# A change to a kernel

A Trainium2 kernel in Tile. Each change is traced through the code before it is run; then its result is given, and at the end why.

## The inputs

From the reference program:

~~~python
D_MODEL = 1024
BATCH = 1
SEQ = 256
DEPTH = 2
N_MIXERS = 3
D_FF = 2816
N_SUB = 3
EPS = 1e-6
A_HEADS = 8
A_DK = D_MODEL // A_HEADS
A_DV = D_MODEL // A_HEADS
A_CHUNK = 64
B_HEADS = 8
B_DH = D_MODEL // (2 * B_HEADS)
B_ROT = B_DH // 4
ROPE_THETA = 500000.0
Q_BLOCK = 128
C_WIDTH = 3
N_A = (DEPTH + 2) // N_MIXERS
N_B = (DEPTH + 1) // N_MIXERS
N_C = DEPTH // N_MIXERS
HEAD_DIM = 64
NSA_HEADS = 8
NSA_KV_GROUPS = 2
NSA_HPG = NSA_HEADS // NSA_KV_GROUPS
NSA_WIDTH = NSA_HEADS * HEAD_DIM
KV_WIDTH = NSA_KV_GROUPS * HEAD_DIM
CMP_BLOCK = 32
CMP_STRIDE = 16
CMP_HIDDEN = 128
SEL_BLOCK = 64
SEL_TOPK = 16
WINDOW = 512
GM_GROUPS = 8
GM_CHUNK = 128
GM_WIDTH = GM_GROUPS * HEAD_DIM
N_BRANCH = 2
ROPE_THETA_2 = 10000.0
NEG = -1e30
FORCE = 1e4
IN_SIZES = [NSA_WIDTH, 6 * KV_WIDTH, 3 * NSA_HEADS, 2 * GM_WIDTH, D_MODEL, D_MODEL]
IN_WIDTH = sum(IN_SIZES)
IN_SPLITS = np.cumsum(IN_SIZES)[:-1].tolist()
_drawn_inputs = setup_inputs
def setup_inputs(seed=0):
    out = dict(first_inputs(seed))
    for name, value in second_inputs(seed + 1).items():
        if name != "x":
            out[name + "_2"] = value
    return out
def setup_inputs(seed=0):
    import zlib
    import numpy as np
    out = dict(_drawn_inputs(seed))
    spreads = {}
    factors = {'a_onorm': 4.339,
     'b_qk_g': 5.111,
     'b_subln': 54.256,
     'cmp_pe_2': 52.242,
     'gm_ln_g_2': 61.268,
     'gm_ln_b_2': 69.567,
     'gm_bs_2': 46.308,
     'cmp_w1_2': 3.975,
     'cmp_w2_2': 3.597,
     'ffn_w_in_2': 3.253,
     'ffn_w_out_2': 3.278}
    for name, (base, spread) in spreads.items():
        noise = np.random.default_rng([zlib.crc32(name.encode()), seed]).standard_normal(out[name].shape)
        drawn = base * np.exp(spread * noise) if base else spread * noise
        out[name] = __import__('jax').numpy.asarray(drawn.astype(out[name].dtype))
    for name, factor in factors.items():
        out[name] = (out[name] * factor).astype(out[name].dtype)
    return out
~~~

## The kernel

This version passes the check below. Parts that the changes do not touch are left out, as marked.

~~~python
import math
from contextlib import ExitStack, contextmanager
import numpy as np
import concourse.bass as bass
import concourse.tile as tile
from concourse import mybir
F32 = mybir.dt.float32
F32R = mybir.dt.float32r
BF16 = mybir.dt.bfloat16
I32 = mybir.dt.int32
AF = mybir.ActivationFunctionType
OP = mybir.AluOpType
AX = mybir.AxisListType
PSUM = bass.MemoryType.PSUM
P = 128
D = 1024
KD = D // P
DFF = 2816
NF = DFF // P
EPS = 1e-6
LAG = 3
HALVES = 8
RAWS = 4
ARAWS = 2
ADA_LATER = 100
ROW_LATER = 15
ROW_STEPS = 2
W_LATER = 15
FFN_TR, QK_TR, HN_TR, MRG_TR, NSA_TR = 2, 1, 3, 2, 2
W5, XS, SG, RING, GF = 4, 4, 2, 5, 5
WARM = 60
ADA_SPAN = {"first": (11, 6), "ffn": (5, 5), "hgrn": (2, 11), "diff": (3, 6), "nsa": (2, 6), "last": (3, 10)}
NSA_PLAN = [(1, "setup"), (2, "spatial_load"), (6, "pick"), (6, "load_w1", 0, 0), (7, "load_w1", 0, 1),
            (8, "load_w1", 1, 0), (8, "load_w1", 1, 1), (9, "hidden", 0, 0), (10, "hidden", 0, 1),
            (12, "hidden", 1, 0), (12, "hidden", 1, 1), (15, "hidden_tr"), (16, "compressed"),
            (18, "compressed_tr"), (12, "spatial", 0), (13, "spatial", 1), (14, "spatial_tr", 0),
            (15, "spatial_tr", 1), (19, "cmp_scores", 0), (22, "cmp_tr", 0), (23, "cmp_out", 0),
            (21, "scores", 0, 0), (25, "weights", 0, 0), (28, "values", 0, 0), (25, "scores", 0, 2),
            (28, "weights", 0, 2), (29, "values", 0, 2), (25, "cmp_scores", 1), (29, "cmp_tr", 1),
            (30, "cmp_out", 1), (29, "scores", 1, 0), (31, "weights", 1, 0), (34, "values", 1, 0),
            (30, "scores", 1, 1), (33, "weights", 1, 1), (34, "values", 1, 1), (34, "scores", 1, 2),
            (36, "weights", 1, 2), (37, "values", 1, 2), (36, "scores", 1, 3), (39, "weights", 1, 3),
            (40, "values", 1, 3)]
HG_LEVELS = (13, 15, 16, 17, 18, 20, 21, 22, 24), (21, 22, 23, 24, 25, 27, 29, 30, 31)
HG_OUT = (24, 26), (31, 33)
DIFF_PLAN = {(0, 0, 0): (10, 13, 19), (0, 1, 0): (12, 16, 21), (0, 1, 2): (13, 15, 21),
             (1, 0, 4): (20, 21, 23), (1, 1, 4): (21, 24, 25), (1, 1, 6): (21, 24, 25)}
def drain(gen):
    for _ in gen:
        pass
def chain_gens(*gens):
    for g in gens:
        yield from g
class Chunk:
    def __init__(self, src, nk, heads=0):
        self.src = src
        self.nk = nk
        self.heads = heads
        self.parts = None
    def hi(self, k):
        return self.parts[k // 2][0][:, k % 2, :]
    def lo(self, k):
        return self.parts[k // 2][1][:, k % 2, :]
class Net:
    def __init__(self, ctx, tc, A):
# ... lines 66 to 68 left out
        self.const = ctx.enter_context(tc.tile_pool(name="const", bufs=1))
        self.keep = ctx.enter_context(tc.tile_pool(name="keep", bufs=1))
        self.rawp = ctx.enter_context(tc.tile_pool(name="raw", bufs=RAWS))
        self.split = ctx.enter_context(tc.tile_pool(name="split", bufs=HALVES))
        self.tmp = ctx.enter_context(tc.tile_pool(name="tmp", bufs=2))
        self.psm = ctx.enter_context(tc.tile_pool(name="psm", bufs=6, space=PSUM))
        self.pst = ctx.enter_context(tc.tile_pool(name="pst", bufs=2, space=PSUM))
# ... lines 76 to 85 left out
        self.now = 0
        self.setup()
    @contextmanager
    def later(self, n):
        p = self.tc.cur_priority
        self.tc.cur_priority = p + n
        yield
        self.tc.cur_priority = self.tc.cur_priority - n
    def t(self, pool, shape, dt=F32, tag=None, bufs=None):
        kw = {} if bufs is None else {"bufs": bufs}
        return pool.tile(shape, dt, tag=tag, name=tag, **kw)
    def bank(self):
        return self.psm.tile([P, 512], F32, tag="mm", name="mm")
    def tbank(self):
        return self.pst.tile([P, 512], F32, tag="tr", name="tr")
    def setup(self):
        nc, A = self.nc, self.A
        k = self.keep
        self.x = self.t(k, [P, 2, D], tag="x")
        self.hT = self.t(k, [P, KD, 2, 2, P], F32R, tag="hT")
        self.S = self.t(k, [P, D], tag="S")
# ... lines 107 to 110 left out
        for i, k in enumerate((3, 7)):
            nc.vector.tensor_copy(self.cs_rows[:, i, :], self.cs[0][:, k:k + 1].to_broadcast([P, P]))
        self.ident = self.t(self.const, [P, P], tag="ident")
        nc.scalar.dma_start(self.ident, A["ident"])
        cm = self.t(self.tmp, [P, P], tag="xs", bufs=XS)
        nc.scalar.dma_start(cm, A["cmask"])
        self.cmask = self.t(self.const, [P, P], BF16, tag="cmaskb")
        nc.vector.tensor_copy(self.cmask, cm)
        self.identb = self.t(self.const, [P, P], BF16, tag="identb")
        nc.vector.tensor_copy(self.identb, self.ident)
        onesf = self.onesf = self.t(self.const, [P, P], tag="onesf")
        nc.vector.memset(onesf, 1.0)
# ... lines 123 to 129 left out
    def condition(self, name):
        nc = self.nc
        c = self.t(self.const, [P, KD], tag=name)
        with nc.allow_non_contiguous_dma("column layout of one small vector"):
            nc.sync.dma_start(c, self.A[name][0].rearrange("(k p) -> p k", p=P))
        cs = self.t(self.const, [P, KD], tag=f"{name}s")
        nc.scalar.activation(cs, c, AF.Silu)
        self.cs.append(cs)
    def add_w(self, src, nk, heads=0):
        c = Chunk(src, nk, heads)
        self.queue.append(("w", c))
        self.chunks.append(c)
        return len(self.chunks) - 1
    def raw(self):
        return self.rawp.tile([P, 2, 512], F32, tag="raw", name="raw")
    def araw(self):
        return self.rawp.tile([P, D], F32, tag="araw", name="araw", bufs=ARAWS)
    def add_ada(self, piece):
        self.queue.append(("a", piece))
    def load_chunk(self, it):
        nc = self.nc
        it.parts = []
        for h in range((it.nk + 1) // 2):
# ... lines 153 to 162 left out
            hi = self.split.tile([P, 2, 512], F32R, tag="hi", name="hi")
            lo = self.split.tile([P, 2, 512], F32R, tag="lo", name="lo")
            r = raw[:, :n, :w]
            nc.scalar.activation(hi[:, :n, :w], r, AF.Copy)
            nc.vector.tensor_sub(lo[:, :n, :w], r, hi[:, :n, :w].bitcast(F32))
            it.parts.append((hi, lo))
# ... lines 169 to 184 left out
    def chunk(self, i, T):
        while self.loaded <= i:
            self.load_next()
        return self.chunks[i]
    def ahead(self):
        while self.loaded < len(self.chunks):
            live = self.chunks[min(self.used):self.loaded + 1]
            if sum((c.nk + 1) // 2 for c in live) > HALVES:
                break
            self.load_next()
    def ada_pieces(self, b, l, j, kind):
        st = {"b": b, "l": l, "j": j, "kind": kind}
        return [(st, q) for q in range(4)]
    def ada(self, piece):
# ... lines 199 to 203 left out
        if q == 0:
# ... lines 205 to 208 left out
            nc.sync.dma_start(st["acc"][0:1, :], A["ada_b" + sfx][l:l + 1, col:col + D])
        if q == 2 and kind == 1:
            nc.sync.dma_start(self.S, A["norm_g" + sfx][l, j:j + 1, :].to_broadcast([P, D]))
        acc = st["acc"]
# ... lines 213 to 218 left out
    def accumulate(self):
        raw, k, acc, b, then = self.araws.pop(0)
        with self.later(ADA_LATER):
            self.nc.vector.scalar_tensor_tensor(acc, raw, self.cs[b][:, k:k + 1], acc, op0=OP.mult, op1=OP.add)
        if then is not None:
            self.row_stages.append(then)
# ... lines 225 to 248 left out
    def row_step(self):
        if self.row_stages:
            try:
                next(self.row_stages[0])
            except StopIteration:
                self.row_stages.pop(0)
                self.row_step()
    def need_row(self, kind, phase):
        while self.rows.get(kind) != phase:
            if not self.row_stages:
                self.accumulate()
            else:
                self.row_step()
    def warm(self):
        ps = self.bank()
        with self.later(1000):
            for _ in range(WARM):
                self.nc.tensor.matmul(ps.rearrange("p (a b) -> p a b", a=4), lhsT=self.ones,
                                      rhs=self.ones[:, None, :].to_broadcast([P, 4, P]), start=True, stop=True)
# ... lines 268 to 270 left out
        hs = slice(h * 512, (h + 1) * 512)
# ... lines 272 to 295 left out
        hs = slice(h * 512, (h + 1) * 512)
# ... lines 297 to 306 left out
    def scaled(self, T, h):
        if self.next_phase is not None:
            self.need_row(1, self.next_phase)
        hs = slice(h * 512, (h + 1) * 512)
        self.xs[T, h] = self.t(self.tmp, [P, 512], tag="xs", bufs=XS)
        self.nc.vector.tensor_mul(self.xs[T, h], self.x[:, T, hs], self.S[:, hs])
    def pre(self, T, halves=(0, 1)):
        nc = self.nc
        self.need_row(0, self.next_phase)
        rstd = self.ss[T][:, 3:4]
        for h in halves:
            hs = slice(h * 512, (h + 1) * 512)
            xs = self.xs.pop((T, h))
            nc.vector.scalar_tensor_tensor(xs, xs, rstd, self.sh[:, hs], op0=OP.mult, op1=OP.add)
            ps = self.transpose4(xs)
            self.hT_evac(T, h, ps)
    def split_evac(self, hi, lo, ps, scale=1.0):
        self.nc.scalar.activation(hi, ps, AF.Copy, scale=scale)
        if scale == 1.0:
            self.nc.vector.tensor_sub(lo, ps, hi.bitcast(F32))
        else:
            self.nc.vector.scalar_tensor_tensor(lo, ps, scale, hi.bitcast(F32), op0=OP.mult, op1=OP.subtract)
    def hT_evac(self, T, h, ps, scale=1.0):
        ks = slice(4 * h, 4 * h + 4)
        self.split_evac(self.hT[:, ks, 0, T, :], self.hT[:, ks, 1, T, :], ps.rearrange("p (k t) -> p k t", k=4), scale)
    def transpose4(self, src, n=4):
        ps = self.tbank()
        for k in range(n):
            self.nc.tensor.transpose(ps[:, k * P:(k + 1) * P], src[:, k * P:(k + 1) * P], self.ident)
        return ps
    def residual(self, T, h, y):
        nc = self.nc
        hs = slice(h * 512, (h + 1) * 512)
        t = self.t(self.tmp, [P, 512], tag="xs", bufs=XS)
        self.need_row(2, self.phase)
        nc.vector.tensor_mul(t, y, self.gates[self.phase][:, hs])
        nc.vector.tensor_add(self.x[:, T, hs], self.x[:, T, hs], t)
        self.norm_half(T, h)
        self.scaled(T, h)
# ... lines 346 to 353 left out
        for T, i in order:
# ... lines 355 to 360 left out
    def defer(self, fn, n=0):
        self.pend.append((self.now + n, fn))
    def tick(self):
        self.row_step()
        while True:
            due = [x for x in self.pend if x[0] <= self.now]
            if not due:
                break
            x = min(due, key=lambda x: x[0])
            self.pend.remove(x)
            x[1]()
        self.now += 1
    def mm3(self, ps, c, ks, lhs, T, start, stop):
        nc = self.nc
        w = c.src[-1][1]
        ps = ps[:, :w]
        for i, k in enumerate(range(c.nk)):
            h, l = lhs(ks + k, T)
            hi, lo = c.hi(k), c.lo(k)
            if w != 512:
                hi, lo = hi[:, :w], lo[:, :w]
            nc.tensor.matmul(ps, lhsT=h, rhs=hi, start=start and i == 0, stop=False)
            nc.tensor.matmul(ps, lhsT=h, rhs=lo, start=False, stop=False)
            nc.tensor.matmul(ps, lhsT=l, rhs=hi, start=False, stop=stop and i == c.nk - 1)
    def h_lhs(self, k, T):
        return self.hT[:, k, 0, T, :], self.hT[:, k, 1, T, :]
    def ffn_order(self, first):
        order = [(b, part, kh) for b in range(5) for part in range(2) for kh in range(2)] + [(5, 0, 0), (5, 0, 1)]
        if first:
            order[:8] = [(0, 0, 0), (0, 1, 0), (1, 0, 0), (0, 0, 1), (0, 1, 1), (1, 0, 1), (1, 1, 0), (1, 1, 1)]
        return order
# ... lines 392 to 405 left out
    def ffn(self, ci, after, first):
        nc = self.nc
        with self.tc.tile_pool(name="act", bufs=1) as ap:
            aT = [ap.tile([P, NF, 2, P], F32R, tag=f"aT{s}", name=f"aT{s}") for s in range(2)]
# ... lines 410 to 412 left out
            def finish(T, b, sg, u):
                nc.vector.tensor_mul(sg, sg, u)
                def tr():
                    ps = self.transpose4(sg)
                    self.split_evac(*(aT[s][:, 4 * b:4 * b + 4, T, :] for s in range(2)),
                                    ps.rearrange("p (k t) -> p k t", t=P))
                self.defer(tr, FFN_TR)
            def step(T, c, i):
# ... lines 421 to 428 left out
                if part == 0:
                    sg = st["sg", b] = ap.tile([P, 512], F32, tag="sg", name="sg", bufs=SG)
# ... lines 431 to 433 left out
            def both_halves(out, ps):
                nc.scalar.activation(out, ps[:, 256:512], AF.Copy)
                nc.vector.tensor_add(out, out, ps[:, 0:256])
            gate = {}
            def feature(f, part, ps):
                if part == 0:
                    g = gate[f] = ap.tile([P, 256], F32, tag="gf", name="gf", bufs=GF)
                    both_halves(g, ps)
                    nc.scalar.activation(g, g, AF.Silu)
                    return
                u, g = ap.tile([P, 256], F32, tag="uf", name="uf", bufs=2), gate.pop(f)
                both_halves(u, ps)
                nc.vector.tensor_mul(u, u, g)
                hi, lo = (aT[s][:, f].rearrange("p a b -> p (a b)") for s in range(2))
                nc.scalar.activation(hi, u, AF.Copy)
                nc.vector.tensor_sub(lo, u, hi.bitcast(F32))
            def feature_block(i0):
                ps = [None] * 4
                b = order[i0][0]
# ... lines 453 to 474 left out
            def out_step(T, c, i):
                st = cur[T]
                h, k = divmod(i, 6)
                if k == 0:
                    st["y"] = self.bank()
                self.mm3(st["y"], c, 4 * k, lambda kk, T: tuple(aT[s][:, kk, T, :] for s in range(2)), T, k == 0, k == 5)
                if k == 5:
                    self.residual(T, h, st["y"])
                    if h == 1:
                        after(T)
# ... lines 485 to 488 left out
    def cols_chunks(self, w, cols):
        out = []
        for c in cols:
            for kh in range(2):
                n = min(512, w.shape[1] - c)
                out.append(([(0, n, w[kh * 512:(kh + 1) * 512, c:c + n])], 4))
        return out
    def out_chunks(self, w):
        return [([(0, 512, w[kh * 512:(kh + 1) * 512, h * 512:(h + 1) * 512])], 4) for kh in range(2) for h in range(2)]
    def hgrn_chunks(self, w_in, w_out):
        return self.cols_chunks(w_in, (2048, 1024, 0, 1536, 512, 3072, 3584, 2560)) + self.out_chunks(w_out)
# ... lines 500 to 521 left out
    def token_major(self, ci, post):
        cur = {}
        def step(T, c, i):
            h, kh = divmod(i, 2)
            if kh == 0:
                cur[T] = self.bank()
            self.mm3(cur[T], c, kh * 4, self.h_lhs, T, kh == 0, kh == 1)
            if kh == 1:
                post(T, h, cur[T])
        yield from self.run_pair(ci, 4, step)
    def cols(self, ci, h, post):
        cur = {}
        def step(T, c, i):
            if i == 0:
                cur[T] = self.bank()
            self.mm3(cur[T], c, i * 4, self.h_lhs, T, i == 0, i == 1)
            if i == 1:
                post(T, h, cur[T])
        yield from self.run_pair(ci, 2, step)
    def proj_out(self, ci, after, lhs=None):
        cur = [{}, {}]
        def step(T, c, i):
            kh, h = divmod(i, 2)
            if kh == 0:
                cur[T][h] = self.bank()
            self.mm3(cur[T][h], c, kh * 4, lhs or self.h_lhs, T, kh == 0, kh == 1)
            if kh == 1:
                self.residual(T, h, cur[T][h])
                if h == 1:
                    after(T)
        yield from self.run_pair(ci, 4, step, order=((0, 0), (0, 1), (1, 0), (0, 2), (0, 3), (1, 1), (1, 2), (1, 3)))
    def rsqrt(self, out, ms, mul=None):
        n = ms.shape[-1]
        if mul is None:
            self.nc.gpsimd.tensor_scalar(ms, ms, EPS, None, op0=OP.add)
        else:
            self.nc.gpsimd.tensor_scalar(ms, ms, EPS, mul, op0=OP.add, op1=OP.mult)
        self.nc.gpsimd.tensor_tensor(out, ms, self.mhalf[:, 0:n], op=OP.pow)
# ... lines 560 to 571 left out
        def tr():
            self.split_evac(hi, lo, self.transpose4(ob).rearrange("p (k t) -> p k t", k=4))
            done.add(key)
        self.defer(tr, wait)
    def hgrn(self, ci, onorm, after):
        nc = self.nc
        with self.tc.tile_pool(name="mixa", bufs=1) as mp:
            def t(shape, tag, dt=F32, bufs=1):
                return mp.tile(shape, dt, tag=tag, name=tag, bufs=bufs)
# ... lines 581 to 592 left out
            def post_v(T, hh, ps):
                v[T, hh] = t([P, 512], f"v{T}")
                nc.scalar.activation(v[T, hh], ps, AF.Copy)
            def post_g(T, hh, ps):
                s = sgo[T, hh] = t([P, 512], f"s{T}")
                nc.scalar.activation(s, ps, AF.Silu)
                s4 = s.rearrange("p (a b) -> p a b", a=4)
                nc.vector.tensor_mul(s4, s4, onb[:, None, :].to_broadcast([P, 4, P]))
            def gates(hh):
                psf = yield from self.feature_major(ci + 2 + 4 * hh)
                for i in range(2):
                    nc.scalar.activation(tot[hh][:, 2 * i:2 * i + 2, :], psf[i].rearrange("p (a b) -> p a b", a=2),
                                         AF.Sigmoid)
                nc.vector.tensor_scalar(kH[hh], tot[hh], -1.0, 1.0, op0=OP.mult, op1=OP.add)
                psq = yield from self.feature_major(ci + 4 + 4 * hh)
                for i in range(2):
                    nc.scalar.activation(qG[hh][:, 2 * i:2 * i + 2, :], psq[i].rearrange("p (a b) -> p a b", a=2),
                                         AF.Silu)
                done.add(("g", hh))
# ... lines 612 to 647 left out
            def grow(hh, n):
                if n == 0:
                    nc.vector.tensor_mul(qG[hh], qG[hh], tot[hh])
                    return
                q4, k4, t4 = (a[hh].rearrange("p h (b two n) -> p (h b) two n", two=2, n=n) for a in (qG, kH, tot))
                g = 4 * 256 // (2 * n)
                lf, rt = t4[:, :, 0, 0:1], t4[:, :, 1, 0:1]
                nc.vector.tensor_mul(q4[:, :, 1, :], q4[:, :, 1, :], lf.to_broadcast([P, g, n]))
                nc.vector.tensor_mul(k4[:, :, 0, :], k4[:, :, 0, :], rt.to_broadcast([P, g, n]))
                if n < 64:
                    nc.vector.tensor_mul(lf, lf, rt)
# ... lines 659 to 671 left out
            def lhs(k, T):
                assert (T, k // 4) in done
                return tuple(oT[k // 4][s][:, k % 4, T, :] for s in range(2))
# ... lines 675 to 682 left out
    def diff_chunks(self, w_in, w_out):
        return self.cols_chunks(w_in, (0, 1024, 512, 1536, 2048, 2560)) + self.out_chunks(w_out)
    def trig(self, pos):
        nc = self.nc
        def t(tag, dt=F32):
            return self.t(self.tmp, [P, 2, 8], dt, tag=tag, bufs=1)
# ... lines 689 to 715 left out
        nc.scalar.activation(cs, r, AF.Sin, scale=-1.0, bias=hp)
# ... lines 717 to 748 left out
    def diff(self, ci, after):
        nc = self.nc
        with self.tc.tile_pool(name="mixb", bufs=1) as mp:
            def t(shape, tag, dt=F32, bufs=1):
                return mp.tile(shape, dt, tag=tag, name=tag, bufs=bufs)
# ... lines 754 to 758 left out
            def post_v(T, h, ps):
                done.add(("v", h, T))
                nc.scalar.activation(v[:, T, h * 512:(h + 1) * 512], ps, AF.Copy)
# ... lines 762 to 786 left out
                    def tr():
                        done.add((i, hh, T))
                        nc.scalar.activation(qkT[i][:, 4 * hh:4 * hh + 4, T, :],
                                             self.transpose4(qn).rearrange("p (a b) -> p a b", a=4),
                                             AF.Copy, scale=gcol[:, i:i + 1])
# ... lines 792 to 794 left out
            def weights(hh, T, h0):
                aT = t([P, 4, P], "aT", bufs=3)
                nc.scalar.activation(aT, self.transpose4(tiles[T, h0]).rearrange("p (a b) -> p a b", a=4), AF.Copy)
                tiles[T, h0] = aT
# ... lines 799 to 847 left out
            def lhs(k, T):
                assert (T, k // 4) in done
                return tuple(oT[k // 4][s][:, k % 4, T, :] for s in range(2))
# ... lines 851 to 858 left out
    def nsa_chunks(self, w_in, pa, pb, w_out):
        out = [([(0, 512, w_in[kh * 512:(kh + 1) * 512, 512:1024])], 4) for kh in range(2)]
        out += self.cols_chunks(w_in, (1816, 1304, 0))
        out += [([(0, 280, w_in[kh * 512:(kh + 1) * 512, 1024:1304])], 4) for kh in range(2)]
        out += [([(0, 512, pb[:, h * 512:(h + 1) * 512])], 4) for h in range(2)]
        out += self.cols_chunks(w_in, (2328, 2840, 3352, 3864))
        out += [([(0, 512, pa[:, h * 512:(h + 1) * 512])], 4, 4) for h in range(2)]
        return out + self.out_chunks(w_out)
    def nsa(self, ci, l, after):
        nc, A = self.nc, self.A
        with self.tc.tile_pool(name="mixn", bufs=1) as mp:
            def t(shape, tag, dt=F32, bufs=1):
                return mp.tile(shape, dt, tag=tag, name=tag, bufs=bufs)
            def ring():
                return t([P, 512], "ring", bufs=RING)
# ... lines 874 to 876 left out
            vcb = t([30, P], "vcb")
            vv = t([P, 2, 2, P], "vv")
            gts = t([P, 2, 24], "gts")
            colsT = t([P, 40], "colsT")
# ... lines 881 to 906 left out
            bsT = colsT[:, 32:40]
            def setup():
                done.add("setup")
                nc.vector.tensor_scalar(cmb, cval, 1.0, 1e30, op0=OP.subtract, op1=OP.mult)
                ps = self.tbank()
                nc.tensor.transpose(ps[:, 0:40], rows, self.ident[0:40, 0:40])
                nc.scalar.activation(colsT, ps[:, 0:40], AF.Copy)
            def spatial_w(h, raw):
                done.add(("w", h))
                pw = self.transpose4(raw[:, h * 512:(h + 1) * 512])
                nc.vector.tensor_mul(wT[:, 4 * h:4 * h + 4, :], pw.rearrange("p (a b) -> p a b", a=4),
                                     wm[:, None, :].to_broadcast([P, 4, P]))
            def spatial_load():
                raw = self.raw().rearrange("p a b -> p (a b)")
                nc.sync.dma_start(raw.rearrange("p (g s) -> p g s", g=8), A["gm_ws_2"][l].rearrange("g t s -> t g s"))
                for h in range(2):
                    self.defer(lambda h=h: spatial_w(h, raw), 3)
            def rope(out, x, T, nh):
                c, s = trig[:, T, 0, :], trig[:, T, 1, :]
                ra, rb = (self.t(self.tmp, [P, 512], tag=n, bufs=k)[:, :nh * 64].rearrange("p (a b) -> p a b", b=64)
                          for n, k in (("xs", XS), ("junk", 1)))
                nc.vector.tensor_mul(rb[:, :, 0:32], x[:, :, 32:64], s[:, None, 0:32].to_broadcast([P, nh, 32]))
                nc.vector.tensor_mul(rb[:, :, 32:64], x[:, :, 0:32], s[:, None, 32:64].to_broadcast([P, nh, 32]))
                nc.vector.tensor_mul(ra, x, c[:, None, :].to_broadcast([P, nh, 64]))
                nc.vector.tensor_add(out, ra, rb)
            def post_v(T, h, ps):
                done.add(("gv", T))
                x = v[:, T, :]
                nc.scalar.activation(x, ps, AF.Gelu_apprx_tanh)
                st = t([P, 10], "lnst", bufs=2)
                nc.vector.bn_stats(st[:, 0:6], x)
                nc.vector.bn_aggr(st[:, 6:8], st[:, 0:6])
                self.rsqrt(st[:, 8:9], st[:, 7:8])
                nc.vector.tensor_scalar(x, x, st[:, 6:7], st[:, 8:9], op0=OP.subtract, op1=OP.mult)
                nc.vector.tensor_mul(x, x, lng[:, 0, :])
                nc.vector.tensor_add(x, x, lng[:, 1, :])
            def post_u(T, h, ps):
                done.add(("u", T))
                nc.scalar.activation(u[:, T, :], ps, AF.Gelu_apprx_tanh)
            def post_q(T, h, ps):
                q = ring()
                q4 = q.rearrange("p (a b c) -> p a b c", a=4, b=2)
                for g in range(2):
                    rope(q4[:, :, g, :], ps[:, g * 256:(g + 1) * 256].rearrange("p (a b) -> p a b", b=64), T, 4)
                def tr():
                    done.add(("q", T))
                    nc.scalar.activation(qT[:, :, T, :], self.transpose4(q).rearrange("p (a b) -> p a b", a=4), AF.Copy)
                self.defer(tr, NSA_TR)
            def key(T, x, seg):
                kr = t([P, 2, 64], "kr", bufs=2)
                rope(kr, x.rearrange("p (a b) -> p a b", b=64), T, 2)
                def tr():
                    done.add(("k", seg))
                    nc.scalar.activation(kall[:, seg, :], self.transpose4(kr.rearrange("p a b -> p (a b)"), 1)[:, 0:P],
                                         AF.Copy)
                self.defer(tr, NSA_TR)
            def post_kv1(T, h, ps):
                kvc[T] = ring()
                for a in range(2):
                    nc.scalar.activation(kvc[T].rearrange("p (x a d) -> p a x d", a=2, d=64)[:, a],
                                         ps[:, 0:256].rearrange("p (x d) -> p x d", d=64), AF.Copy,
                                         scale=sel[:, 64 + a:65 + a])
                nc.scalar.activation(vv[:, T, 0, :], ps[:, 384:512], AF.Copy)
                key(T, ps[:, 256:384], 1 - T)
            def post_kv2(T, h, ps):
                done.add(("kv2", T))
                nc.scalar.activation(vv[:, T, 1, :], ps[:, 128:256], AF.Copy)
                nc.scalar.activation(gts[:, T, :], ps[:, 256:280], AF.Tanh, scale=0.5)
                nc.vector.tensor_scalar(gts[:, T, :], gts[:, T, :], 0.5, 0.5, op0=OP.mult, op1=OP.add)
                key(T, ps[:, 0:128], 2 + T)
            def post_ga(T, h, ps):
                if T not in tga:
                    tga[T] = t([P, D], f"g{T}")
                nc.scalar.activation(tga[T][:, h * 512:(h + 1) * 512], ps, AF.Tanh, scale=0.5)
            def post_pb(T, h, ps):
                if h == 0:
                    m = t([P, D], f"m{T}")
                    mrg[T, 0], mrg[T, 1] = m[:, 0:512], m[:, 512:]
                nc.scalar.activation(mrg[T, h], ps, AF.Copy)
            def post_gb(T, h, ps):
                a, m = ring(), mrg[T, h]
                nc.scalar.activation(a, ps, AF.Tanh, scale=0.5)
                nc.vector.scalar_tensor_tensor(m, a, 1.0, m, op0=OP.add, op1=OP.mult)
            def post_pa(T, h, ps):
                m, a = mrg[T, h], tga[T][:, h * 512:(h + 1) * 512]
                nc.vector.scalar_tensor_tensor(a, a, 1.0, ps, op0=OP.add, op1=OP.mult)
                nc.vector.tensor_add(m, m, a)
                self.defer(lambda: self.hT_evac(T, h, self.transpose4(m), 0.5), MRG_TR)
            def proj(ci, lhs, post):
                def step(T, c, i):
                    ps = self.bank()
                    self.mm3(ps, c, 0, lhs, T, True, True)
                    post(T, i, ps)
                return self.run_pair(ci, 2, step)
            def spatial(h):
                assert {("u", 0), ("u", 1), ("gv", 0), ("gv", 1), ("w", h)} <= done
                done.add(("sp", h))
                ps = self.bank()
                for i in range(4):
                    g = 4 * h + i
                    nc.tensor.matmul(ps[:, i * P:(i + 1) * P].rearrange("p (a b) -> p a b", a=2),
                                     lhsT=wT[:, g, :], rhs=v[:, :, g * 64:(g + 1) * 64], start=True, stop=True)
                gs = slice(4 * h, 4 * h + 4)
                pv = ps.rearrange("p (g t c) -> p t g c", g=4, t=2)
                for T in range(2):
                    y = self.t(self.tmp, [P, 512], tag="xs", bufs=XS)[:, 0:256].rearrange("p (a b) -> p a b", a=4)
                    ug = u[:, T, :].rearrange("p (g c) -> p g c", g=8)[:, gs, :]
                    nc.vector.tensor_add(y, pv[:, T], bsT[:, gs, None].to_broadcast([P, 4, 64]))
                    nc.vector.tensor_mul(ug, y, ug)
            def spatial_tr(T):
                assert {("sp", 0), ("sp", 1)} <= done
                ybT[T] = [t([P, 4, P], f"y{s}{T}", F32R) for s in range(2)]
                self.split_evac(*ybT[T], self.transpose4(u[:, T, :]).rearrange("p (a b) -> p a b", a=4))
            blk, w1, ph, hs = {}, {}, {}, {}
            def pick():
                assert "setup" in done
                ps = self.bank()
                for T in range(2):
                    for x in range(4):
                        o = (x * 2 + T) * 64
                        nc.tensor.matmul(ps[:, o:o + 64], lhsT=kvc[T][:, x * P:(x + 1) * P], rhs=sel[:, 0:64],
                                         start=True, stop=True)
                pv = ps.rearrange("p (j g n b) -> p j g n b", j=2, g=2, b=8)
                for j in range(2):
                    blk[j] = ring()[:, 0:480].rearrange("p (m g n) -> p m g n", m=16, g=2)
                    for a in range(2):
                        nc.vector.tensor_add(blk[j][:, 8 * a:8 * a + 8], pv[:, j, :, a:a + 15, :]
                                             .rearrange("p g n b -> p b g n"),
                                             peT[:, j, 8 * a:8 * a + 8, None, None].to_broadcast([P, 8, 2, 15]))
            def load_w1(j, i):
                w1[j, i] = self.raw().rearrange("p a (b f) -> p (a b) f", f=P)
                nc.sync.dma_start(w1[j, i], A["cmp_w1_2"][l, j].rearrange("l d f -> (l d) f")[i * D:(i + 1) * D]
                                  .rearrange("(m p) f -> p m f", p=P))
            def hidden(j, i):
                done.add(("h", j, i))
                if i == 0:
                    ph[j] = self.bank()
                else:
                    assert ("h", j, 0) in done
                for m in range(8 * i, 8 * i + 8):
                    nc.tensor.matmul(ph[j][0:30, 0:P], lhsT=blk[j][:, m].rearrange("p g n -> p (g n)"),
                                     rhs=w1[j, i][:, m % 8, :], start=m == 0, stop=m == 15)
                if i == 1:
                    hs[j] = t([30, P], "hs", bufs=2)
                    nc.scalar.activation(hs[j], ph[j][0:30, 0:P], AF.Tanh, scale=0.5)
                    nc.vector.scalar_tensor_tensor(hs[j], hs[j], 1.0, ph[j][0:30, 0:P], op0=OP.add, op1=OP.mult)
            hsT = t([P, 2, 32], "hsT")
            def hidden_tr():
                assert {("h", 0, 1), ("h", 1, 1)} <= done
                done.add("ht")
                pt = self.tbank()
                for j in range(2):
                    nc.tensor.transpose(pt[:, j * 32:j * 32 + 30], hs[j], self.ident[0:30, 0:30])
                nc.scalar.activation(hsT[:, :, 0:30], pt[:, 0:64].rearrange("p (a b) -> p a b", a=2)[:, :, 0:30],
                                     AF.Copy, scale=0.5)
            kr = t([30, 2, P], "krc")
            def compressed():
                assert "ht" in done
                done.add("c")
                pk = self.bank()
                for j in range(2):
                    nc.tensor.matmul(pk[0:30, j * P:(j + 1) * P], lhsT=hsT[:, j, 0:30],
                                     rhs=w2[:, j].rearrange("p a b -> p (a b)"), start=True, stop=True)
                x = pk[0:30, 0:P].rearrange("p (c h d) -> p c h d", c=2, h=2)
                ra, rb = (kr[:, i, :].rearrange("p (c h d) -> p c h d", c=2, h=2) for i in range(2))
                cc, ss = (ccs[:, i, :].rearrange("p (c h d) -> p c h d", c=2, h=2) for i in range(2))
                nc.vector.tensor_mul(ra, x, cc)
                for h in range(2):
                    nc.vector.tensor_mul(rb[:, :, h, :], x[:, :, 1 - h, :], ss[:, :, h, :])
                nc.vector.tensor_add(ra, ra, rb)
                nc.vector.tensor_mul(vcb, pk[0:30, P:2 * P], cbd)
            def compressed_tr():
                assert "c" in done
                done.add("kc")
                pt = self.tbank()
                nc.tensor.transpose(pt[:, 0:30], kr[:, 0, :], self.ident[0:30, 0:30])
                for g in range(2):
                    gp = slice(g * 64, (g + 1) * 64)
                    nc.scalar.activation(kcT[gp, 0:15], pt[gp, g * 15:(g + 1) * 15], AF.Copy)
            pcs, es, pTs = {}, {}, {}
            def cmp_scores(T):
                assert {("q", T), "kc", ("kv2", T)} <= done
                sc = [self.bank()[:, 0:64].rearrange("p (i n) -> p i n", n=16) for _ in range(2)]
                st = t([P, 3, 2, 4], "cst")
                pc = pcs[T] = t([P, 4, 2, 15], "pc")
# ... lines 1092 to 1096 left out
                for i in range(4):
                    for g in range(2):
                        gp = slice(g * 64, (g + 1) * 64)
                        nc.tensor.matmul(sc[g][:, i, 0:15], lhsT=qT[gp, i, T, :], rhs=kcT[gp, 0:15],
                                         start=False, stop=True, skip_group_check=True)
                for g in range(2):
                    nc.vector.tensor_reduce(st[:, 0, g, :], sc[g][:, :, 0:15], axis=AX.X, op=OP.max)
                    nc.vector.tensor_sub(pcg[:, g], sc[g][:, :, 0:15], st[:, 0, g, :, None].to_broadcast([P, 4, 15]))
                nc.scalar.activation(pc, pc, AF.Exp, scale=0.125)
                nc.vector.tensor_reduce(st[:, 1], pcg, axis=AX.X, op=OP.add)
                nc.vector.reciprocal(st[:, 2], st[:, 1])
# ... lines 1108 to 1111 left out
            def cmp_tr(T):
                pt = self.tbank()
                for i in range(4):
                    nc.tensor.transpose(pt[0:30, i * P:(i + 1) * P], pcs[T][:, i].rearrange("p g n -> p (g n)"), self.ident)
                pcs[T] = ring()
                nc.scalar.activation(pcs[T][0:30, :], pt[0:30, :], AF.Copy)
            def cmp_out(T):
                ybank[T] = self.bank()
                nc.tensor.matmul(ybank[T], lhsT=vcb, rhs=pcs[T][0:30, :], start=True, stop=False, skip_group_check=True)
            def scores(T, i0):
                assert {("q", T)} | {("k", x) for x in ((1, 2) if T == 0 else range(4))} <= done
                np_, w = (2, P) if T == 0 else (1, 2 * P)
                sc = [self.bank() for _ in range(2)]
                for g in range(2):
                    s4 = sc[g].rearrange("p (a b) -> p a b", b=P)
# ... lines 1127 to 1130 left out
                for i in range(np_):
                    for g in range(2):
                        gp = slice(g * 64, (g + 1) * 64)
                        ks = kall[gp, 1:3, :] if T == 0 else kall[gp, :, :]
                        n = 256 * (T + 1)
                        nc.tensor.matmul(sc[g][:, i * n:(i + 1) * n], lhsT=qT[gp, i0 + i, T, :],
                                         rhs=ks.rearrange("p a b -> p (a b)"),
                                         start=False, stop=True, skip_group_check=True)
                n = 2 * np_
                es[T, i0] = []
                for g in range(2):
                    st = t([P, 3, 4], "sst", bufs=4)
                    mx, sm, rc = (st[:, k, 0:n] for k in range(3))
                    s2 = sc[g].rearrange("p (a b) -> p a b", b=w)
                    nc.vector.tensor_reduce(mx, s2, axis=AX.X, op=OP.max)
                    nc.vector.tensor_scalar(mx, mx, -0.125, None, op0=OP.mult)
                    e = ring()
                    e2 = e.rearrange("p (a b) -> p a b", b=w)
                    for k in range(n):
                        nc.scalar.activation(e2[:, k, :], s2[:, k, :], AF.Exp, scale=0.125, bias=mx[:, k:k + 1],
                                             accum_out=sm[:, k:k + 1])
                    nc.vector.reciprocal(rc, sm)
                    r2 = rc.rearrange("p (a b) -> p a b", b=2)
                    gt = gts[:, T, :].rearrange("p (h b) -> p h b", b=3)[:, g * 4 + i0:g * 4 + i0 + np_, 1:3]
                    nc.vector.tensor_mul(r2, r2, gt)
                    nc.vector.tensor_mul(e2, e2, rc[:, :, None].to_broadcast([P, n, w]))
                    es[T, i0].append(e)
            def weights(T, i0):
                pTs[T, i0] = []
                for g in range(2):
                    pT = ring().rearrange("p (a b) -> p a b", a=4)
                    nc.scalar.activation(pT, self.transpose4(es[T, i0][g]).rearrange("p (a b) -> p a b", a=4), AF.Copy)
                    pTs[T, i0].append(pT)
            def values(T, i0):
                assert {("kv2", 0), ("kv2", T)} <= done
                np_ = 2 - T
                done.add(("val", T, i0))
                assert T in ybank
                for g in range(2):
                    pT = pTs[T, i0][g]
                    for k in range(4):
                        i, br, kt = (i0 + k // 2, k % 2, 0) if T == 0 else (i0, k // 2, (1, 0, 0, 1)[k])
                        end = k == 3 and i == 3
                        nc.tensor.matmul(ybank[T][g * 64:(g + 1) * 64, i * P:(i + 1) * P],
                                         lhsT=vv[:, kt, br, g * 64:(g + 1) * 64], rhs=pT[:, k, :],
                                         start=False, stop=end, skip_group_check=True)
                if i0 + np_ == 4:
                    assert all(("val", T, x) in done for x in range(0, 4, np_))
                    yaT[T] = [t([P, 4, P], f"y{s}{T}", F32R) for s in range(2)]
                    self.split_evac(*yaT[T], ybank[T].rearrange("p (a b) -> p a b", a=4))
            for n, fn, *args in NSA_PLAN:
                self.defer(lambda fn=locals()[fn], args=args: fn(*args), n - 1)
            def lhs(y):
                return lambda k, T: (y[T][0][:, k, :], y[T][1][:, k, :])
            drain(chain_gens(self.cols(ci, 0, post_kv1), self.cols(ci + 2, 0, post_v), self.cols(ci + 4, 0, post_u),
                             self.cols(ci + 6, 0, post_q), self.cols(ci + 8, 0, post_kv2),
                             proj(ci + 10, lhs(ybT), post_pb),
                             *(self.cols(ci + 12 + 2 * h, h, post_ga) for h in range(2)),
                             *(self.cols(ci + 16 + 2 * h, h, post_gb) for h in range(2)),
                             proj(ci + 20, lhs(yaT), post_pa), self.proj_out(ci + 22, after)))
def consts():
    t = np.arange(P)
    lm = np.zeros((P, 6, 32), np.int32)
    s_, t_ = t[:, None] % 32, np.arange(32)[None, :]
    lm[:, 0] = s_ == t_
    for i, n in enumerate((1, 2, 4, 8, 16)):
        lm[:, i + 1] = (s_ // (2 * n) == t_ // (2 * n)) & (s_ // n % 2 == 0) & (t_ // n % 2 == 1)
    cm = np.where(t[None, :] > t[:, None], np.float32(-1e30), np.float32(0.0))
    invf = (500000.0 ** (-np.arange(0, 16, 2) / 16.0)).astype(np.float32)
    inv2 = np.float32(1) / (10000.0 ** (np.arange(0, 64, 2) / 64.0)).astype(np.float32)
    def tables(pos):
        ang = (pos.astype(np.float32)[:, None] * inv2[None, :]).astype(np.float64)
        c, s = np.cos(ang).astype(np.float32), np.sin(ang).astype(np.float32)
        return np.stack([np.concatenate([c, c], -1), np.concatenate([-s, s], -1)], 1)
    start = 16 * np.arange(15)
    ct = tables(start + 31)
    ctrig = np.tile(np.concatenate([ct, ct], -1), (2, 1, 1))
    cdiag = np.kron(np.eye(2), np.ones((15, 64))).astype(np.float32)
    valid = (start[None, :] + 31 <= np.arange(256)[:, None]).astype(np.float32).reshape(2, P, 15)
    pairs = np.concatenate([t[:, None] // 2 == np.arange(64)[None, :], t[:, None] % 2 == np.arange(2)[None, :]], 1)
    return {"ident": np.eye(P, dtype=np.float32), "lmasks": lm, "cmask": cm, "invf": invf,
            "trig2": tables(np.arange(256)).reshape(2, P, 2, 64), "ctrig": ctrig, "cdiag": cdiag,
            "cvalid": valid, "pairs": pairs.astype(np.float32), "triu": (t[:, None] <= t[None, :]).astype(np.float32)}
def phases(A, which=None):
    out = []
    for b in range(2):
        s = "_2" if b else ""
        wi, wo = (A["ffn_wi"], A["ffn_wo"]) if b == 0 else (A["ffn_w_in_2"], A["ffn_w_out_2"])
        for l in range(2):
            out.append((b, l, 0, ("ffn", wi[l, 0], wo[l, 0])))
            out.append((b, l, 1, (("hgrn", "diff")[l] if b == 0 else "nsa", l)))
            out.append((b, l, 2, ("ffn", wi[l, 1], wo[l, 1])))
    return out if which is None else [out[i] for i in which]
def build(ctx, tc, A, which=None):
    net = Net(ctx, tc, A)
    nc = tc.nc
    ph = phases(A, which)
    starts = []
    net.next_phase = ph[0][:3]
    def diff_prep():
        net.diff_prep(A["b_qk_g"][0], A["b_lam"][0], A["b_subln"][0], 0.8 - 0.6 * math.exp(-0.3))
    def second_half():
        for kind in (1, 0):
            net.ada_first(kind, 1)
        for T in range(2):
            net.scaled(T, 1)
            net.pre(T, (1,))
    for i, (b, l, j, spec) in enumerate(ph):
        ada = net.ada_pieces(b, l, j, 2)
        if i + 1 < len(ph):
            b2, l2, j2, _ = ph[i + 1]
            ada += net.ada_pieces(b2, l2, j2, 1) + net.ada_pieces(b2, l2, j2, 0)
        if spec[0] == "ffn":
# ... lines 1244 to 1251 left out
        done = 0
        for n, spec_ in enumerate(cs):
            if i == 0 and n == 3:
                net.queue.append(("f", second_half))
            if i + 1 < len(ph) and ph[i + 1][3][0] == "diff" and n == len(cs) // 2:
                net.queue.append(("f", diff_prep))
            net.add_w(*spec_)
            skip, tail = ADA_SPAN["first" if i == 0 else spec[0] if i + 1 < len(ph) else "last"]
            want = max(0, n + 1 - skip) * len(ada) // (len(cs) - skip - tail)
            while done < min(want, len(ada)):
# ... lines 1262 to 1265 left out
    for T in range(2):
# ... lines 1267 to 1270 left out
    for T in range(2):
# ... lines 1272 to 1274 left out
    net.condition("c_2")
    for i, (b, l, j, spec) in enumerate(ph):
        last = i + 1 == len(ph)
        net.phase = b, l, j
        net.next_phase = None if last else ph[i + 1][:3]
        def after(T):
            if not last:
                net.pre(T)
            else:
                for h in range(2):
                    o, rstd = net.xs.pop((T, h)), net.ss[T][:, 3:4]
                    if h == 0:
                        nc.scalar.activation(o, o, AF.Copy, scale=rstd)
                    else:
                        nc.vector.tensor_scalar(o, o, rstd, None, op0=OP.mult)
                    nc.sync.dma_start(A["out"][0, T * P:(T + 1) * P, h * 512:(h + 1) * 512], o)
        if last:
# ... lines 1292 to 1301 left out
_INS = ["x", "c", "positions", "ada_w", "ada_b", "norm_g", "ffn_wi", "ffn_wo", "a_w_in", "a_w_out", "a_onorm",
# ... lines 1303 to 1305 left out
def kernel(**inputs):
# ... lines 1307 to 1311 left out
    A = {n: nc.dram_tensor(n, a.shape, mybir.dt.from_np(a.dtype), kind="ExternalInput").ap()
         for n, a in arrays.items()}
    A["out"] = nc.dram_tensor("out", (1, 256, D), F32, kind="ExternalOutput").ap()
# ... lines 1315 to 1319 left out
~~~

## The check

Each version is built for the chip and then run in the instruction-level simulator with its race detector on. The run must end, and the outputs must be finite and agree with the reference within bounds. A version can fail by a data race, a semaphore race, a deadlock, NaN or inf, wrong values, a read of memory that it has not written, or a refusal by the build. The simulator fills memory that was never written with NaN and refuses most reads of bytes that still belong to an earlier tile. Tile gives a tile its slot at its first write; tiles of one tag take their slots in the order in which the code first writes them, while other ready work may be reordered; a deadlock over slots is found when the kernel is built.

## Change 1, to the kernel above

~~~diff
--- before.py
+++ after.py
@@ -30,9 +30,8 @@
 W5, XS, SG, RING, GF = 4, 4, 2, 5, 5
 WARM = 60
 ADA_SPAN = {"first": (11, 6), "ffn": (5, 5), "hgrn": (2, 11), "diff": (3, 6), "nsa": (2, 6), "last": (3, 10)}
-NSA_PLAN = [(1, "setup"), (2, "spatial_load"), (6, "pick"), (6, "load_w1", 0, 0), (7, "load_w1", 0, 1),
-            (8, "load_w1", 1, 0), (8, "load_w1", 1, 1), (9, "hidden", 0, 0), (10, "hidden", 0, 1),
-            (12, "hidden", 1, 0), (12, "hidden", 1, 1), (15, "hidden_tr"), (16, "compressed"),
+NSA_PLAN = [(1, "setup"), (2, "spatial_load"), (6, "pick"), (6, "load_w1", 0, 0), (7, "load_w1", 1, 0),
+            (8, "load_w1", 0, 1), (8, "load_w1", 1, 1), (10, "hidden", 0), (12, "hidden", 1), (15, "hidden_tr"), (16, "compressed"),
             (18, "compressed_tr"), (12, "spatial", 0), (13, "spatial", 1), (14, "spatial_tr", 0),
             (15, "spatial_tr", 1), (19, "cmp_scores", 0), (22, "cmp_tr", 0), (23, "cmp_out", 0),
             (21, "scores", 0, 0), (25, "weights", 0, 0), (28, "values", 0, 0), (25, "scores", 0, 2),
@@ -1037,26 +1036,31 @@
                 w1[j, i] = self.raw().rearrange("p a (b f) -> p (a b) f", f=P)
                 nc.sync.dma_start(w1[j, i], A["cmp_w1_2"][l, j].rearrange("l d f -> (l d) f")[i * D:(i + 1) * D]
                                   .rearrange("(m p) f -> p m f", p=P))
-            def hidden(j, i):
-                done.add(("h", j, i))
+            def hidden(i):
+                done.add(("h", i))
                 if i == 0:
-                    ph[j] = self.bank()
+                    for j in range(2):
+                        ph[j] = self.bank()[j * 64:j * 64 + 30, 0:P]
                 else:
-                    assert ("h", j, 0) in done
+                    assert ("h", 0) in done
                 for m in range(8 * i, 8 * i + 8):
-                    nc.tensor.matmul(ph[j][0:30, 0:P], lhsT=blk[j][:, m].rearrange("p g n -> p (g n)"),
-                                     rhs=w1[j, i][:, m % 8, :], start=m == 0, stop=m == 15)
+                    for j in range(2):
+                        nc.tensor.matmul(ph[j], lhsT=blk[j][:, m].rearrange("p g n -> p (g n)"),
+                                         rhs=w1[j, i][:, m % 8, :], start=m == 0, stop=m == 15)
                 if i == 1:
-                    hs[j] = t([30, P], "hs", bufs=2)
-                    nc.scalar.activation(hs[j], ph[j][0:30, 0:P], AF.Tanh, scale=0.5)
-                    nc.vector.scalar_tensor_tensor(hs[j], hs[j], 1.0, ph[j][0:30, 0:P], op0=OP.add, op1=OP.mult)
+                    h2 = t([P, P], "hs")
+                    for j in range(2):
+                        hs[j] = h2[j * 64:j * 64 + 30, :]
+                        nc.scalar.activation(hs[j], ph[j], AF.Tanh, scale=0.5)
+                        nc.vector.scalar_tensor_tensor(hs[j], hs[j], 1.0, ph[j], op0=OP.add, op1=OP.mult)
             hsT = t([P, 2, 32], "hsT")
             def hidden_tr():
-                assert {("h", 0, 1), ("h", 1, 1)} <= done
+                assert ("h", 1) in done
                 done.add("ht")
                 pt = self.tbank()
                 for j in range(2):
-                    nc.tensor.transpose(pt[:, j * 32:j * 32 + 30], hs[j], self.ident[0:30, 0:30])
+                    nc.tensor.transpose(pt[:, j * 32:j * 32 + 30], hs[j],
+                                        self.ident[j * 64:j * 64 + 30, j * 64:j * 64 + 30])
                 nc.scalar.activation(hsT[:, :, 0:30], pt[:, 0:64].rearrange("p (a b) -> p a b", a=2)[:, :, 0:30],
                                      AF.Copy, scale=0.5)
             kr = t([30, 2, P], "krc")
@@ -1166,13 +1170,12 @@
                 np_ = 2 - T
                 done.add(("val", T, i0))
                 assert T in ybank
-                for g in range(2):
-                    pT = pTs[T, i0][g]
-                    for k in range(4):
-                        i, br, kt = (i0 + k // 2, k % 2, 0) if T == 0 else (i0, k // 2, (1, 0, 0, 1)[k])
-                        end = k == 3 and i == 3
+                for k in range(4):
+                    i, br, kt = (i0 + k // 2, k % 2, 0) if T == 0 else (i0, k // 2, (1, 0, 0, 1)[k])
+                    end = k == 3 and i == 3
+                    for g in range(2):
                         nc.tensor.matmul(ybank[T][g * 64:(g + 1) * 64, i * P:(i + 1) * P],
-                                         lhsT=vv[:, kt, br, g * 64:(g + 1) * 64], rhs=pT[:, k, :],
+                                         lhsT=vv[:, kt, br, g * 64:(g + 1) * 64], rhs=pTs[T, i0][g][:, k, :],
                                          start=False, stop=end, skip_group_check=True)
                 if i0 + np_ == 4:
                     assert all(("val", T, x) in done for x in range(0, 4, np_))
~~~

### Trace

1. The diff, hunk by hunk.
- Hunk 1, `NSA_PLAN`: the `load_w1` order becomes (0,0), (1,0), (0,1), (1,1) at 6, 7, 8, 8. Four `hidden` calls at 9, 10, 12, 12 become two at 10 and 12. This touches tag `raw` (4 slots) and tag `mm` (6 banks).
- Hunk 2, `hidden(i)`: both `ph[j]` banks are taken at `i == 0`, at partitions `j*64:j*64+30`, and the matmuls of the two `j` interleave. Tag `hs` goes from two [30,128] slots to one [128,128] tile `h2`.
- Hunk 2, `hidden_tr`: new `done` key, and the identity slice becomes `[j*64:j*64+30, j*64:j*64+30]`.
- Hunk 3, `values`: the `g` and `k` loops swap; operands and flags are unchanged.

2. Plan timing. `defer(..., n - 1)` runs an entry on tick n-1, and `min` takes the earliest listed among equals. `pick` (6) fills `blk` before `hidden(0)` (10). `hidden(0)` reads `w1[0,0]` and `w1[1,0]`, traced at 6 and 7. `hidden(1)` (12) reads `w1[0,1]` and `w1[1,1]`, both traced at 8. Keys: `("h", 0)` is added at 10 and asserted at 12; `("h", 1)` is added at 12 and asserted at 15. Every dict entry exists when read.

3. Do the two interleaved groups clear each other's written-bits? `self.bank()` is called inside `for j in range(2)`, so `ph[0]` and `ph[1]` are separate tiles and two live tiles hold separate banks.
- m=0: j=0 `start=True` on bank A, partitions 0:30; j=1 `start=True` on bank B, partitions 64:94.
- m=7 and m=8: both flags false, each adds in its own bank.
- m=15: `stop=True` for both.

The Trainium skill, "PSUM — Partial Sum Buffer", states that a first matmul clears bits only in the bank that holds its output, on the quadrants it writes. B's start leaves A alone, and each sum collects 16 terms.

4. Shapes and tile position. `lhsT=blk[j][:, m]` is [128, 2×15=30], `rhs=w1[j, i][:, m % 8, :]` is [128,128], and the output is [30,128]. For j=1 the output starts at partition 64. The Trainium skill, "TensorE: Matmul & The Clock Gate", allows row and column positions 0/32/64/96, the column taken from the output's start partition. A 30-wide output at 64:94 lies inside quadrant 2. Both operands start at partition 0 and take all 128 partitions, so the row tile is the full array.

5. The gate on `h2`. For j=1, `activation(hs[1], ph[1], Tanh)` reads PSUM partitions 64:94 and writes SBUF partitions 64:94. `scalar_tensor_tensor(hs[1], hs[1], 1.0, ph[1])` has one SBUF input and one PSUM input, both starting at 64, with an immediate scalar. The one-PSUM-input limit holds, and no pair of SBUF inputs in different quadrants arises. Partitions 30:64 and 94:128 of `h2` are never written; the only readers are the slices `hs[j]`, so those bytes are never read. `hs` has `bufs=1` and is taken once per `nsa` call, in a pool opened per call. Its space falls from 2×512 to 512 bytes per partition.

6. Slots of `raw`. The four `w1` tiles are still written at 6, 7, 8, 8. Earlier, `w1[0,0]` was freed at 9 and `w1[0,1]` at 10. Now `w1[0,0]` and `w1[1,0]` are last read at 10, the other two at 12. Can a weight chunk wait on a slot in a cycle? A chunk load traced at tick 9 to 10 may wait for `hidden(0)`, and `hidden(0)` needs only `blk`, two loaded `w1` tiles and two banks. The passing version also held all four slots from 8 to 9; the hold grows by one tick. Whether a matmul ahead of `hidden(0)` on TensorE needs such a chunk depends on `load_next`, `run_pair` and part of `load_chunk`, which are left out. The printed lines show no cycle.

7. Slots of `mm`. Before: `ph[0]` lived from 9 to 10 and `ph[1]` at 12 only. Now two banks live from 10 to 12. In that span `cols` holds up to two `cur[T]` banks, which makes 4. At 12, `hidden(1)` is listed before `spatial(0)`, and its evacuation needs only `h2`. Even with `spatial(0)`'s bank the count is 5 of 6, so a slot remains.

8. The transposes in `hidden_tr`. `pt = self.tbank()` is one tile, one bank.
- j=0: input `hs[0]` at partitions 0:30, identity `[0:30, 0:30]`, output `pt[:, 0:30]`.
- j=1: input `hs[1]` at partitions 64:94, identity `[64:94, 64:94]`, output `pt[:, 32:62]`.

The identity slice is a diagonal block of `np.eye(P)`, a 30×30 identity, and it starts on the same partition as its input. Each transpose alone is legal and gives `hs[j].T`.

9. Do the two transposes use the same row tile? The row position follows the operands' start partition: row 0 for j=0, row 64 for j=1. In the passing version both `hs[j]` and `ident[0:30, 0:30]` started at partition 0, a single row tile. Now two row tiles write one bank, both across all 128 output partitions, so they share every quadrant of it; columns 0:30 and 32:62 are disjoint, but a different address in the bank does not help. The Trainium skill, "PSUM — Partial Sum Buffer", states that different row tiles may not access one bank at the same time, that software has to synchronise them, and that two such writes of one tiling mode into one bank and quadrant raise the collision error.

10. Does anything separate them? They are adjacent in `for j in range(2)`, and Tile gives two TensorE instructions on one tile queue order only. Matmuls start and end in order, but those on different row groups overlap. The j=1 transpose waits for VectorE's write of `hs[1]`, traced three ticks earlier; that wait concerns VectorE and says nothing of the j=0 transpose having finished. The code elsewhere avoids this layout: `cmp_scores` and `scores` take `sc = [self.bank() ... for _ in range(2)]`, one bank per row group `gp`. `hidden_tr` has a single `pt`, so the two writes are an unordered PSUM bank conflict.

11. Downstream. `activation(hsT[:, :, 0:30], ...)` reads columns 0:30 and 32:62, exactly those written. `compressed` is untouched.

12. `values`. For T=0, i0=0: k=0..3 give (i, br) = (0,0), (0,1), (1,0), (1,1). For T=1, i0=3: br = 0,0,1,1 and kt = 1,0,0,1, with `end` at k=3 for both g. g=0 writes partitions 0:64 and g=1 writes 64:128 of `ybank[T]`: different column tiles, different quadrants, operands on all 128 rows. `cmp_out` set the bits over the whole bank with `start=True`, since `vcb` is [30,128] and the rhs 512 wide. Every matmul here has `start=False`, and each element receives its terms in the same k order as before. The sums are unchanged.

13. Weighing. Build legality, written-bits and reads of unwritten bytes close in steps 3 to 5, 8 and 12. A slot deadlock on `raw` is possible only through omitted lines, and would be met at build if it existed; nothing printed shows it. The fault that the printed lines do show is in steps 9 and 10: two transposes from row tiles 0 and 64 into the single bank `pt`, with no wait between them, on each `nsa` call. The forecast is that the version builds and fails at the first `hidden_tr` with a PSUM bank conflict.

Verdict before the run: it fails with a data race (chance of passing: 22 in 100).

### Result

The version failed with a data race.

~~~text
PsumBankConflict: PSUM bank conflict (core 0): PE WRITE(tr_12962) and the earlier PE WRITE(tr_12962) both use PSUM bank 7, partitions 0-31, and nothing orders them: the earlier instruction is PE instruction #6912 and engine PE is only synchronized with PE instructions through #6883. PSUM collision: two Tensor Engine matmuls from different row tiles (stationary operands at SBUF partitions 0 and 64, tiling mode 32x128) write the same PSUM bank quadrant (partitions 0-127 and 0-127) without ordering. The PE array runs different row tiles of one tiling mode concurrently; on trn2 this is NRT error 1004 (PSUM_COLLISION) at 4 or more fp32 columns per matmul and silently wrong sums at 1-2 columns.
Prior Instruction I-12963 :  PE Matmult out=[dt.float32@tr_12962_set:[[512, 128], [1, 30]]] in=[dt.float32@ident_87_set:[[128, 30], [1, 30]], dt.float32@hs_12850_set:[[128, 30], [1, 128]]] start_tensor_calc=True stop_tensor_calc=True is_transpose=True tile_size=(32, 128) tile_position=(0, 0) 
Current Instruction I-12964 :  PE Matmult out=[dt.float32@tr_12962_set+32:[[512, 128], [1, 30]]] in=[dt.float32@ident_87_set+8256:[[128, 30], [1, 30]], dt.float32@hs_12850_set+8192:[[128, 30], [1, 128]]] start_tensor_calc=True stop_tensor_calc=True is_transpose=True tile_size=(32, 128) tile_position=(64, 0)  update:S[PE_49]+=2
~~~

## Trying a fix

Steps 9 and 10 found it: I-12963 at `tile_position=(0, 0)` and I-12964 at `(64, 0)` both write tile `tr_12962` in bank 7, with PE synchronized only through #6883. A bank per transpose keeps both partition ranges of `h2`.

~~~diff
--- before.py
+++ after.py
@@ -1058,10 +1058,9 @@
                 assert ("h", 1) in done
                 done.add("ht")
-                pt = self.tbank()
                 for j in range(2):
-                    nc.tensor.transpose(pt[:, j * 32:j * 32 + 30], hs[j],
+                    pt = self.tbank()
+                    nc.tensor.transpose(pt[:, 0:30], hs[j],
                                         self.ident[j * 64:j * 64 + 30, j * 64:j * 64 + 30])
-                nc.scalar.activation(hsT[:, :, 0:30], pt[:, 0:64].rearrange("p (a b) -> p a b", a=2)[:, :, 0:30],
-                                     AF.Copy, scale=0.5)
+                    nc.scalar.activation(hsT[:, j, 0:30], pt[:, 0:30], AF.Copy, scale=0.5)
             kr = t([30, 2, P], "krc")
             def compressed():
~~~

The transposes from rows 0 and 64 now write two live tiles in separate banks, so their overlap is harmless. Each is evacuated by its own activation before a later `tr` tile can take its slot. The cost is one more turn of the two `tr` slots, with no cyclic wait visible. `hsT` receives the same values. The regrouped `values` and the second `nsa` call lie past the reported stop, unseen, which leaves a small risk. Chance of passing: 88 in 100.

The patched version passed the check.

The run confirms that the fault is gone and that `values` and both `nsa` calls pass in the simulator; the patched version was not run on a chip. The patch cures the fault: the two transposes no longer share a bank, so they may still overlap. It gives up the single evacuation of both halves, which becomes two activations.

## Why change 1 failed

The deciding rule is in the message and in the Trainium skill, "PSUM — Partial Sum Buffer": different row tiles of one tiling mode may not write one bank quadrant unless software orders them. Before the change both inputs started at partition 0, so one row tile protected the shared `pt`.

A chip would be harmed when the two writes overlap: at 30 fp32 columns the skill and the message give error 1004 (not run on a chip).

The trace in hindsight. Steps 9 and 10 decided it, and both hold: step 9 found two row tiles on the single `pt`, and step 10 found nothing that orders them.

Step 6 left a `raw` slot cycle open on left-out lines (`load_next`, `run_pair`, part of `load_chunk`). Step 7's count of 5 of 6 banks took, without `run_pair`, two `cur[T]` banks as the others live. The build succeeded, so there is no slot deadlock, though it does not prove the count itself. The patched version differs only in `hidden_tr`, so its pass bears out what steps 3 to 5 and 12 say of the other hunks, in the simulator and together. The trace named no second fault, and the run showed none.

To carry over. When a change moves a matmul or transpose operand to another start partition, recheck every TensorE write into the same PSUM tile: writes from different row tiles of one tiling mode that share a quadrant need a PSUM tile each, or a wait or an explicit drain between them, even with disjoint columns.
